# A change to a kernel

A Trainium2 kernel in raw Bass. Each change is traced through the code before it is run; then its result is given, and at the end why.

## The inputs

From the reference program:

~~~python
D_MODEL = 1024
BATCH = 1
SEQ = 1024
DEPTH = 1
HEAD_DIM = 64
N_Q_HEADS = 8
N_KV_HEADS = 2
GROUP = N_Q_HEADS // N_KV_HEADS
ATTN_WIDTH = N_Q_HEADS * HEAD_DIM
KV_WIDTH = N_KV_HEADS * HEAD_DIM
WINDOW = 128
BLOCK = 128
ROPE_THETA = 10000.0
LRU_WIDTH = D_MODEL // 2
LRU_HEADS = 8
LRU_BLOCK = LRU_WIDTH // LRU_HEADS
LRU_C = 8.0
CONV_WIDTH = 4
N_EXPERTS = 32
TOP_K = 4
D_EXPERT = D_MODEL
SWIGLU_LIMIT = 7.0
SWIGLU_ALPHA = 1.702
MOE_CHUNK = 128
NORM_EPS = 1e-6
NEG_INF = -1e30
IN_SPLITS = (ATTN_WIDTH, KV_WIDTH, KV_WIDTH, LRU_WIDTH, LRU_WIDTH, D_MODEL, D_MODEL)
IN_WIDTH = sum(IN_SPLITS)
kernel_name = "hybrid_swa_sink_rglru_moe_block"
_drawn_inputs = setup_inputs
def setup_inputs(seed: int = 0) -> dict:
    key = jax.random.key(seed)
    ks = jax.random.split(key, 24)
    f32 = jnp.float32
    nrm = lambda k, shape, scale: jax.random.normal(k, shape, f32) * scale
    a0 = jax.random.uniform(ks[9], (DEPTH, LRU_WIDTH), f32, 0.9, 0.999)
    s0 = a0 ** (1.0 / LRU_C)
    lru_lambda = jnp.log(s0) - jnp.log1p(-s0)
    return {
        "x": nrm(ks[0], (BATCH, SEQ, D_MODEL), 1.0),
        "positions": jnp.broadcast_to(jnp.arange(SEQ, dtype=jnp.int32), (BATCH, SEQ)),
        "norm_mix_g": 1.0 + nrm(ks[1], (DEPTH, D_MODEL), 0.02),
        "w_in": nrm(ks[2], (DEPTH, D_MODEL, IN_WIDTH), D_MODEL ** -0.5),
        "conv_w": nrm(ks[3], (DEPTH, CONV_WIDTH, LRU_WIDTH), CONV_WIDTH ** -0.5),
        "conv_b": nrm(ks[4], (DEPTH, LRU_WIDTH), 0.01),
        "w_rg": nrm(ks[5], (DEPTH, LRU_HEADS, LRU_BLOCK, LRU_BLOCK), LRU_BLOCK ** -0.5),
        "b_rg": nrm(ks[6], (DEPTH, LRU_WIDTH), 0.01),
        "w_ig": nrm(ks[7], (DEPTH, LRU_HEADS, LRU_BLOCK, LRU_BLOCK), LRU_BLOCK ** -0.5),
        "b_ig": nrm(ks[8], (DEPTH, LRU_WIDTH), 0.01),
        "lru_lambda": lru_lambda,
        "attn_sinks": nrm(ks[10], (DEPTH, N_Q_HEADS), 0.5),
        "w_attn_o": nrm(ks[11], (DEPTH, ATTN_WIDTH, D_MODEL), ATTN_WIDTH ** -0.5),
        "w_lru_o": nrm(ks[12], (DEPTH, LRU_WIDTH, D_MODEL), LRU_WIDTH ** -0.5),
        "w_out": nrm(ks[13], (DEPTH, D_MODEL, D_MODEL), D_MODEL ** -0.5),
        "norm_ffn_g": 1.0 + nrm(ks[14], (DEPTH, D_MODEL), 0.02),
        "w_router": nrm(ks[15], (DEPTH, D_MODEL, N_EXPERTS), D_MODEL ** -0.5),
        "b_router": nrm(ks[16], (DEPTH, N_EXPERTS), 0.01),
        "w_gate_up": nrm(ks[17], (DEPTH, N_EXPERTS, D_MODEL, 2 * D_EXPERT), D_MODEL ** -0.5),
        "b_gate_up": nrm(ks[18], (DEPTH, N_EXPERTS, 2 * D_EXPERT), 0.01),
        "w_down": nrm(ks[19], (DEPTH, N_EXPERTS, D_EXPERT, D_MODEL), D_EXPERT ** -0.5),
        "b_down": nrm(ks[20], (DEPTH, N_EXPERTS, D_MODEL), 0.01),
        "norm_final_g": 1.0 + nrm(ks[21], (D_MODEL,), 0.02),
    }
def setup_inputs(seed=0):
    import zlib
    import numpy as np
    out = dict(_drawn_inputs(seed))
    spreads = {}
    factors = {'b_rg': 22.093,
     'b_ig': 7.015,
     'attn_sinks': 8.0,
     'b_gate_up': 8.0,
     'b_down': 8.0,
     'norm_final_g': 7.556}
    for name, (base, spread) in spreads.items():
        noise = np.random.default_rng([zlib.crc32(name.encode()), seed]).standard_normal(out[name].shape)
        drawn = base * np.exp(spread * noise) if base else spread * noise
        out[name] = __import__('jax').numpy.asarray(drawn.astype(out[name].dtype))
    for name, factor in factors.items():
        out[name] = (out[name] * factor).astype(out[name].dtype)
    return out
~~~

## The kernel

This version passes the check below. Parts that the changes do not touch are left out, as marked.

~~~python
import concourse.bass as bass
from concourse import mybir
from contextlib import ExitStack
import math
SEQ, D = 1024, 1024
P = 128
NT = SEQ // P
KD = D // P
HALF = 512
N_Q, N_KV, HD = 8, 2, 64
GROUP = N_Q // N_KV
QW, KVW, LW = N_Q * HD, N_KV * HD, D // 2
LM = LW // P
# ... lines 14 to 20 left out
QUART = P // TAIL
QC = D // QUART
UNIT = KD * HALF
SHIFT = 4
SUBS = 24
NBUF = 4
TAIL_ROWS_AT, TAIL_GU_AT, TAIL_ACT_AT, NEXT_ROWS_AT = 13, 16, 21, 20
ACT_T = (12, 18)
FILL = 16
OBUF = 3
BRANCH = [("x", m, th) for th in range(2) for m in range(LM)]
for q, m in enumerate((0, 2)):
    BRANCH += [("y", q, 0)] + [(g, m_, th) for m_ in (m, m + 1) for g in ("r", "i") for th in range(2)]
BRANCH += [("y", m, 0) for m in (2, 3)] + [("y", m, 1) for m in range(LM)]
IN_ORDER = ("x", "y", "kv", "q")
FAR = 4096
# ... lines 37 to 43 stand in the diff
MAGIC = 12582912.0
def hybrid_decoder_block(nc, x, positions, norm_mix_g, w_in, conv_w, conv_b, w_rg, b_rg, w_ig, b_ig,
                         lru_lambda, attn_sinks, w_attn_o, w_lru_o, w_out, norm_ffn_g, w_router, b_router,
                         w_gate_up, b_gate_up, w_down, b_down, norm_final_g, inv_freq, out):
    f32, bf16, i32, u32 = mybir.dt.float32, mybir.dt.bfloat16, mybir.dt.int32, mybir.dt.uint32
    ALU, ACT = mybir.AluOpType, mybir.ActivationFunctionType
    AX = mybir.AxisListType.X
    ds = bass.ds
    h2_rows = nc.dram_tensor("h2_rows", [SEQ, D], f32, kind="Internal").ap()
    acc_rows = nc.dram_tensor("acc_rows", [SEQ, D], f32, kind="Internal").ap()
    slot_tab = nc.dram_tensor("slot_tab", [NE * SEQ + P, 4], i32, kind="Internal").ap()
    x_t = x[0].rearrange("(t p) d -> t p d", p=P)
    out_t = out[0].rearrange("(t p) d -> t p d", p=P)
    h2_t = h2_rows.rearrange("(t p) d -> t p d", p=P)
# ... lines 58 to 61 left out
    OFF_GL = OFF_GA + D
    w_out_v = w_out[0].rearrange("(k p) n -> p k n", p=P)
    wgu_v = w_gate_up[0].rearrange("e (k p) n -> p e k n", p=P)
    wdn_v = w_down[0].rearrange("e (k p) n -> p e k n", p=P)
    ctx = ExitStack()
    with ctx:
        def sb(name, shape, dt=f32):
            return ctx.enter_context(nc.sbuf_tensor(name, shape, dt))
        def sem(name):
            return ctx.enter_context(nc.semaphore(name))
        f32r = mybir.dt.float32r
        def sub_unit(n):
            if n < 16:
                return n // 4, 2 * (n % 4)
            return 4 + (n - 16) // 2 % 2, 4 * ((n - 16) // 4) + 2 * (n % 2)
        def next_base():
# ... lines 78 to 89 stand in the diff
        w_lo = over("w_lo", [P, NBUF, 2 * HALF], at_ring, 3 * UNIT)
        rows_hi, rows_lo = over("rows_hi", [P, D], at_m, 5632), over("rows_lo", [P, D], at_m, 5632 + D)
        act_hi, act_lo = over("act_hi", [P, D], at_a, A_COLS - 2 * D), over("act_lo", [P, D], at_a, A_COLS - D)
        def half_slot(n, count=1):
            return ring[:, n * UNIT // 2:(n + count) * UNIT // 2]
        def unit_view(ap, k):
            return ap.rearrange("p (k n) -> p k n", k=k)
        def f32r_view(name, slot_, shape):
            return nc.alloc_sbuf_tensor_at(name, [P] + shape, f32r, offset=at_ring + 4 * int(slot_ * UNIT))
        hT_hi, hT_lo = f32r_view("hT_hi", 4, [KD, SEQ]), f32r_view("hT_lo", 6, [KD, SEQ])
        lruT = unit_view(half_slot(0, 2), LM)
        wxr_sb, wyr_sb = unit_view(half_slot(0, 2), KD), unit_view(half_slot(2, 2), KD)
        wxr_lo, wyr_lo = f32r_view("wxr_lo", 0, [KD, LW]), f32r_view("wyr_lo", 1, [KD, LW])
        wxr_hi, wyr_hi = f32r_view("wxr_hi", 2, [KD, LW]), f32r_view("wyr_hi", 3, [KD, LW])
        wkv_sb, wkv_lo = unit_view(half_slot(4), KD), f32r_view("wkv_lo", 2, [KD, 2 * KVW])
        wkv_hi = f32r_view("wkv_hi", 2.5, [KD, 2 * KVW])
        wq_sb = unit_view(region_m[:, 0:UNIT], KD)
        wq_lo, wq_hi = (nc.alloc_sbuf_tensor_at(n, [P, KD, QW], f32r, offset=at_m + 4 * UNIT * q) for q, n in enumerate(("wq_lo", "wq_hi")))
        wao_sb, wlo_sb = unit_view(half_slot(4, 2), GROUP), unit_view(half_slot(6, 2), LM)
        wao_lo, wlo_lo = f32r_view("wao_lo", 2, [GROUP, D]), f32r_view("wlo_lo", 3, [LM, D])
# ... lines 110 to 112 left out
        mask_first = sb("mask_first", [P, 2 * P])[:]
        xin = unit_view(region_m[:, 0:NT * D], NT)
        xr = unit_view(region_m[:, 0:LM * (SEQ + 3)], LM)
        xc = unit_view(region_m[:, LM * (SEQ + 3):LM * (SEQ + 3) + LM * SEQ], LM)
        merged = unit_view(region_m[:, 0:KD * SEQ], KD)
        rows_g = [region_m[:, 0:D], region_m[:, 2 * D:3 * D]]
        yrow = [region_m[:, D:2 * D], region_m[:, 3 * D:4 * D]]
        rows_tg = region_m[:, 4 * D:5 * D]
        rowsT_tail = region_m[:, 5120:5120 + KD * TAIL]
        actT_tail = region_m[:, 5376:5376 + 2 * P]
        sel_cur = region_m[:, 7680:7680 + P].bitcast(bf16).rearrange("p (u s) -> p u s", u=2)
        igate = unit_view(region_s[:, :], LM)
# ... lines 125 to 128 left out
        gfin = region_s[:, 3 * SEQ:4 * SEQ]
        at = [0]
        def take(n):
            at[0] += n
            assert at[0] <= A_COLS, at[0]
            return region_a[:, at[0] - n:at[0]]
        qk = take((N_Q + N_KV) * HD).rearrange("p (h d) -> p h d", d=HD)
        ropa = take((N_Q + N_KV) * HD // 2).rearrange("p (h d) -> p h d", d=HD // 2)
        ropb = take((N_Q + N_KV) * HD // 2).rearrange("p (h d) -> p h d", d=HD // 2)
        qT = take(GROUP * P).rearrange("p (h q) -> p h q", h=GROUP)
        kT = take(4 * P)
        vrow = take(4 * P).rearrange("p (b d) -> p b d", b=4)
        prob = [take(GROUP * 2 * P).rearrange("p (h k) -> p h k", h=GROUP) for _ in range(N_KV)]
        pT = [take(2 * GROUP * P), half_slot(3)[:, 0:2 * GROUP * P]]
        prob_last = half_slot(3)[:, 2 * GROUP * P:4 * GROUP * P].rearrange("p (h k) -> p h k", h=GROUP)
        bd = pT[0].rearrange("p (g m n) -> p g m n", g=2, m=LM)
        cos, sin = (take(NT * 32).rearrange("p (t d) -> p t d", t=NT) for _ in range(2))
        squares, ang, turn = region_a[:, 0:D], unit_view(region_a[:, D:D + NT * 32], NT), unit_view(region_a[:, D + NT * 32:D + 2 * NT * 32], NT)
        a2 = prob[0].rearrange("p h k -> p (h k)")
        at[0] = 0
        sgate = [[take(HALF) for _ in range(2)] for _ in range(2)]
        def pieces(name, count, width):
            col = at[0]
            take(count * width)
            return [over(f"{name}{n}", [P, width], at_a, col + n * width)[:] for n in range(count)]
        g_hi = [over(f"g_hi{n}", [P, 2 * P], at_m, 7 * SEQ + n * 2 * P)[:] for n in range(2)]
        o_hi, o_lo = pieces("o_hi", OBUF, HALF), pieces("o_lo", OBUF, HALF)
        ow_hi = pieces("ow_hi", 2 * GROUP, P)
        bstage = half_slot(4, 2)[:, 0:3 * D]
        wo_lo = [over(f"wo_lo{q}", [P, UNIT], at_ring, (4 + q) * UNIT) for q in range(2)]
        wo_hi = [over(f"wo_hi{q}", [P, UNIT], at_ring, (6 + q) * UNIT) for q in range(2)]
        m_hi = [over(f"m_hi{q}", [P, KD, P], at_s, 1536 + q * D) for q in range(2)]
        m_lo = over("m_lo", [P, KD, SEQ], at_m, 0)
        at[0] = 0
        xb = [take(D), take(D)]
        h2 = [take(D), take(D)]
        h2T, gffn = take(D), take(D)
        logit = take(NT * NE).rearrange("p (t e) -> p t e", t=NT)
        top_v = take(NT * 8).rearrange("p (t k) -> p t k", t=NT)
        top_i = take(NT * 8).bitcast(u32).rearrange("p (t k) -> p t k", t=NT)
# ... lines 169 to 175 stand in the diff
        def scratch(n):
            d_at[0] += n
            return ring[:, d_at[0] - n:d_at[0]]
        entry = scratch(NT * TOPK * 4).bitcast(i32).rearrange("p (t k w) -> p t k w", t=NT, k=TOPK)
        slot_i = scratch(NT * TOPK).bitcast(i32).rearrange("p (t k) -> p t k", t=NT)
        mask_b = scratch(NE * NT // 2).bitcast(bf16).rearrange("p (t e) -> p t e", t=NT)
        oh4 = scratch(NT * TOPK * NE).rearrange("p (t k e) -> p t k e", t=NT, k=TOPK)
        at_slot = scratch(NT * NE).rearrange("p (t e) -> p t e", t=NT)
        slot_f = scratch(NT * TOPK).rearrange("p (t k) -> p t k", t=NT)
        top_f = scratch(NT * 8).rearrange("p (t k) -> p t k", t=NT)
        gate4 = scratch(NT * TOPK).rearrange("p (t k) -> p t k", t=NT)
        gsum = scratch(NT)
        cnt, nch, cinc, cexc, ended, begun, oh_c = (scratch(NE) for _ in range(7))
        tab_c = scratch(4)
        tab_f = scratch(8 * NJ)[0:1].rearrange("p (q j) -> p q j", q=8)
        fin = [ring[:, t * D:(t + 1) * D] for t in range(NT)]
        fjunk = ring[:, NT * D:(NT + 1) * D]
        ident = sb("ident", [P, P])
        mask = sb("mask", [P, 2 * P])
        wrt = sb("wrt", [P, KD, NE])
        ones_b, tri_b = sb("ones_b", [P, P], bf16), sb("tri_b", [P, P], bf16)
        iota_e = sb("iota_e", [P, NE])
        one_column = sb("one_column", [P, 2])
        iota_p, eps = (one_column[:, n:n + 1] for n in range(2))
        iota_t = sb("iota_t", [P, NT])
        brt = sb("brt", [P, NE])
        gmix = sb("gmix", [P, KD])
        pos_i, pos_f = sb("pos_i", [P, NT], i32), sb("pos_f", [P, NT])
        freq = sb("freq", [P, HD // 2])
        convw, convb = sb("convw", [P, CONV, LM]), sb("convb", [P, LM])
        brg, big, lam = sb("brg", [P, LM]), sb("big", [P, LM]), sb("lam", [P, LM])
        clam = sb("clam", [P, 6, LM])
        sink = sb("sink", [P, N_Q])
        ssq, rms, rinv = sb("ssq", [P, 3, NT]), sb("rms", [P, 3, NT]), sb("rinv", [P, 3, NT])
        mx, negm, sume, esink, rden = (sb(n, [P, N_Q]) for n in ("mx", "negm", "sume", "esink", "rden"))
        step_table = sb("step_table", [P, NJ], i32)
        ends = sb("ends", [P, 1], i32)
        meta, meta_t = (sb(n, [P, 2, 4], i32) for n in ("meta", "meta_t"))
        add_at = sb("add_at", [P, 2], i32)
        quart = sb("quart", [P, 1], i32)
        eq = sb("eq", [P, NE], bf16)
        fill = sb("fill", [P, FILL, 4], i32)
        psum = ctx.enter_context(nc.psum_tensor("psum", [P, 8 * HALF], f32))
        def bank(n, count=1):
            return psum[:, n * HALF:(n + count) * HALF]
# ... lines 221 to 259 left out
        sel_ready, gsig_done, glu_step, act_done, actT_mm, actT_done, y_done, added = (
            sem(n) for n in ("sel_ready", "gsig_done", "glu_step", "act_done", "actT_mm", "actT_done", "y_done", "added"))
        trowsT_mm, trowsT_done, tgate_mm, tup_mm, tgsig_done, tglu_step, tact_done, tactT_mm, tactT_done, tdown_mm, ty_done, tadded = (
            sem(n) for n in ("trowsT_mm", "trowsT_done", "tgate_mm", "tup_mm", "tgsig_done", "tglu_step", "tact_done",
# ... lines 264 to 273 left out
        def wait_reg(eng, signal, value):
            eng.wait_ge(signal, value)
            eng.sem_inc(reg_seen)
# ... lines 277 to 280 left out
        def _(sp):
# ... lines 282 to 305 left out
            sp.wait_ge(scan_done, LM)
# ... lines 307 to 323 left out
            sp.dma_start(wo_sb[0], w_out_v[:, :, 0:HALF]).then_inc(wo_in[0], 16)
            sp.wait_ge(gate_mm, KD * KD)
            sp.dma_start(wo_sb[1], w_out_v[:, :, HALF:D]).then_inc(wo_in[1], 16)
            sp.wait_ge(o_mm, 16 * KD)
            def unit(i, e):
                col = (0, D, HALF, D + HALF, 0, HALF)[i]
                src = wgu_v if i < 4 else wdn_v
                s_ = src[:, e, :, col:col + HALF] if isinstance(e, int) else (
                    src[:, ds(e, 1), :, col:col + HALF].rearrange("p a k n -> p (a k) n"))
# ... lines 333 to 345 left out
            with sp.Fori(0, MAXS) as j:
                _, _, tail, before, more, _, e_next = load_step(sp, j)
                with sp.If(more > 0):
                    for i in range(NU):
                        wait_reg(sp, unit_mm[i], j + 1)
                        if i in (0, 1):
                            wait_reg(sp, (tgate_mm, tup_mm)[i], before + tail + 1)
                        if i == 4:
                            wait_reg(sp, tdown_mm, before + tail + 1)
# ... lines 355 to 357 left out
            _, _, _, tails, _, _, _ = load_step(sp, total)
# ... lines 359 to 369 left out
        def _(pe):
# ... lines 371 to 384 left out
            def branch(n):
# ... lines 386 to 388 left out
                cols, toks = slice(m * P, (m + 1) * P), slice(th * HALF, (th + 1) * HALF)
# ... lines 390 to 471 left out
            def values(b):
# ... lines 473 to 480 left out
                for kb in range(2):
                    for g in range(N_KV):
                        last = mm(value_bank(b)[64 * g:64 * g + 64, :], vrow[:, (b + kb) % 4, 64 * g:64 * g + 64],
                                  pT[g][:, kb * HALF:(kb + 1) * HALF], start=(kb == 0), stop=(kb == 1))
# ... lines 485 to 489 left out
            def gate_piece(n):
# ... lines 491 to 496 left out
                for q in range(2):
                    cols = slice(q * P, (q + 1) * P)
                    for th in range(2):
                        mm(gate_bank(th, q), hi[:, cols], hT_hi[:, k, th * HALF:(th + 1) * HALF], start=first, stop=False)
                    for th in range(2):
                        mm(gate_bank(th, q), hi[:, cols], hT_lo[:, k, th * HALF:(th + 1) * HALF], start=False, stop=False)
                    for th in range(2):
                        last = mm(gate_bank(th, q), lo[:, cols], hT_hi[:, k, th * HALF:(th + 1) * HALF], start=False, stop=final)
# ... lines 505 to 537 left out
            pe.wait_ge(lru_done, LM)
# ... lines 539 to 582 left out
            for t in range(NT + 3):
                if t < NT:
# ... lines 585 to 587 left out
                    for half in range(2):
                        for k in range(KD):
# ... lines 590 to 592 left out
                            right = slice(k * HALF, (k + 1) * HALF)
# ... lines 594 to 625 left out
            BIAS_COL = (0, D, HALF, D + HALF, 2 * D, 2 * D + HALF)
            with pe.Fori(0, MAXS // 2) as pair:
                for u in range(2):
                    j = pair * 2 + u
                    with pe.If(j < total):
                        _, _, tail, before, more, _, _ = load_step(pe, j)
# ... lines 632 to 634 left out
                        def piece(n):
# ... lines 636 to 639 left out
                            for q in range(2):
                                ks = slice((k0 + q) * P, (k0 + q + 1) * P)
                                wh = w_hi[:, buf, q * HALF:(q + 1) * HALF]
# ... lines 643 to 645 left out
                            for q in range(2):
                                last = mm(bank(i), hi[:, (k0 + q) * P:(k0 + q + 1) * P], w_lo[:, buf, q * HALF:(q + 1) * HALF],
                                          start=False, stop=False)
                            last.then_inc(sub_mm, 1)
                            if k0 + 2 == KD:
                                if i == 0:
                                    pe.wait_ge(sel_ready, j + 1)
                                bias(bank(i), i, 0, HALF, P).then_inc(unit_mm[i], 1)
                        def tail_product(dst, units, stat_of):
                            for k in range(KD):
                                for q in range(QUART):
                                    i, c = units[q // 2], QC * (q % 2)
                                    mm(dst[TAIL * q:TAIL * (q + 1), :], stat_of(k), wu[i][:, k, c:c + QC], start=(k == 0), stop=False)
                            for q in range(QUART):
                                last = bias(dst[TAIL * q:TAIL * (q + 1), :], units[q // 2], QC * (q % 2), QC, TAIL)
                            return last
                        pe.wait_ge(rows_lo_done, j + 1)
                        for n in range(SUBS):
                            if n in ACT_T:
                                half = ACT_T.index(n)
                                pe.wait_ge(act_done, j * 2 + half + 1)
                                for k in range(4):
                                    last = tr(bank(2 * half)[:, k * P:(k + 1) * P], act_rows[half][:, k * P:(k + 1) * P], ident[:])
                                last.then_inc(actT_mm, 1)
                            if n == 12:
                                wait_reg(pe, ty_done, before + 1)
                            if n == TAIL_ROWS_AT:
                                with pe.If(tail > 0):
                                    wait_reg(pe, trows_in, before * 16 + 16)
# ... lines 675 to 681 left out
                            if n == TAIL_GU_AT:
                                with pe.If(tail > 0):
                                    wait_reg(pe, trowsT_done, before + 1)
                                    rows_of = lambda k: rowsT_tail[:, k * TAIL:(k + 1) * TAIL]
                                    tail_product(bank(1)[:, 0:QC], (0, 2), rows_of).then_inc(tgate_mm, 1)
                                    tail_product(bank(0)[:, 0:QC], (1, 3), rows_of).then_inc(tup_mm, 1)
# ... lines 688 to 691 left out
                            if n == TAIL_ACT_AT:
                                with pe.If(tail > 0):
                                    wait_reg(pe, tact_done, before + 1)
                                    for half in range(2):
                                        last = tr(bank(3)[:, half * P:(half + 1) * P], tail_act[:, half * P:(half + 1) * P], ident[:])
                                    last.then_inc(tactT_mm, 1)
                            piece(n)
                        with pe.If(tail > 0):
                            wait_reg(pe, tactT_done, before + 1)
                            acts_of = lambda k: actT_tail[:, (k % 2) * P + TAIL * (k // 2):(k % 2) * P + TAIL * (k // 2 + 1)]
                            tail_product(bank(3)[:, QC:2 * QC], (4, 5), acts_of).then_inc(tdown_mm, 1)
                        pe.nop()
        @block.scalar
        def _(act):
# ... lines 706 to 708 left out
            def square(t):
# ... lines 710 to 712 left out
                act.activation(rms[:, 0, t:t + 1], ssq[:, 0, t:t + 1], ACT.Sqrt, bias=eps[:], scale=1.0 / D).then_inc(rms_done, 1)
# ... lines 714 to 721 left out
            def branch_copy(n):
                kind, m, th = BRANCH[n]
                act.wait_ge(branch_mm, n + 1)
                if kind in ("r", "i"):
                    dst = xr[:, m, 3 + th * HALF:3 + (th + 1) * HALF] if kind == "r" else igate[:, m, th * HALF:(th + 1) * HALF]
                    act.activation(dst, bank(4 + n % 4), ACT.Sigmoid, bias=(brg if kind == "r" else big)[:, m:m + 1]).then_inc(branch_out, 1)
                else:
                    dst = xr[:, m, 3 + th * HALF:3 + (th + 1) * HALF] if kind == "x" else lruT[:, m, th * HALF:(th + 1) * HALF]
# ... lines 730 to 749 left out
            def decay(m):
                act.wait_ge(ix_done, m + 1)
                act.activation(xc[:, m, :], xr[:, m, 3:3 + SEQ], ACT.Exp, scale=clam[:, 5, m:m + 1]).then_inc(expa_done, 1)
                act.wait_ge(expa_done, 2 * m + 1)
                act.activation(xr[:, m, 3:3 + SEQ], xr[:, m, 3:3 + SEQ], ACT.Tanh, scale=clam[:, 5, m:m + 1]).then_inc(expa_done, 1)
# ... lines 755 to 761 left out
            for m in range(LM):
                act.wait_ge(om_done, m + 1)
                act.activation(xr[:, m, 3:3 + SEQ], xr[:, m, 3:3 + SEQ], ACT.Sqrt, scale=-1.0).then_inc(sqrt_done, 1)
# ... lines 765 to 774 left out
            for m in range(LM):
# ... lines 776 to 802 left out
            def oT_out(b):
                if b == 0:
                    act.wait_ge(lru_done, LM)
# ... lines 806 to 837 left out
            def out_high(p_):
# ... lines 839 to 844 left out
                act.activation(o_hi[p_ % OBUF], (oT, lruT)[q][:, k, th * HALF:(th + 1) * HALF], ACT.Copy).then_inc(o_hi_done, 1)
# ... lines 846 to 870 left out
            def wo_high(q):
# ... lines 872 to 875 left out
                cols = slice((q % 4) * D, (q % 4 + 1) * D)
# ... lines 877 to 893 left out
            for t in range(NT):
# ... lines 895 to 900 left out
                act.activation(rms[:, 1, t:t + 1], ssq[:, 1, t:t + 1], ACT.Sqrt, bias=eps[:], scale=1.0 / D).then_inc(rms_done, 1)
# ... lines 902 to 912 left out
            def high(n, j):
# ... lines 914 to 917 left out
                act.activation(w_hi[:, n % NBUF, :], place[i][:, k0 * HALF:(k0 + 2) * HALF], ACT.Copy).then_inc(hi_done, 1)
# ... lines 919 to 927 left out
            with act.Fori(0, MAXS // 2) as pair:
                for u in range(2):
                    j = pair * 2 + u
                    with act.If(j < total):
                        _, _, tail, before, more, _, _ = load_step(act, j)
                        def sigmoid(half):
                            act.wait_ge(unit_mm[2 * half], j + 1)
                            act.activation(gsig[half], bank(2 * half), ACT.Sigmoid, scale=ALPHA).then_inc(gsig_done, 1)
                        def actT_out(half):
                            act.wait_ge(actT_mm, j * 2 + half + 1)
                            act.activation(act_hi[:, half * HALF:(half + 1) * HALF], bank(2 * half), ACT.Copy).then_inc(actT_done, 1)
                        def output(half):
                            act.wait_ge(unit_mm[4 + half], j + 1)
                            act.activation(yrow[u][:, half * HALF:(half + 1) * HALF], bank(4 + half), ACT.Copy,
                                           scale=meta[:, u, 1:2].bitcast(f32)).then_inc(y_done, 1)
                        for n in range(NBUF, SUBS):
# ... lines 944 to 952 stand in the diff
                                    act.activation(rowsT_tail, bank(7)[:, 0:KD * TAIL], ACT.Copy).then_inc(trowsT_done, 1)
                            if n == 19:
                                with act.If(tail > 0):
                                    wait_reg(act, tgate_mm, before + 2)
                                    act.activation(tail_sig, bank(1)[:, 0:QC], ACT.Sigmoid, scale=ALPHA).then_inc(tgsig_done, 1)
                            if n == 20:
                                actT_out(1)
                        with act.If(tail > 0):
                            wait_reg(act, tactT_mm, before + 1)
                            act.activation(actT_tail, bank(3)[:, 0:2 * P], ACT.Copy).then_inc(tactT_done, 1)
                        with act.If(more > 0):
                            wait_reg(act, rowsT_mm, j + 2)
                            rowsT_out()
# ... lines 966 to 974 left out
                        with act.If(tail > 0):
                            wait_reg(act, tdown_mm, before + 2)
                            wait_reg(act, tadded, before * 16 + 16)
                            act.activation(yrow_t, bank(3)[:, QC:2 * QC], ACT.Copy,
                                           scale=meta_t[:, u, 1:2].bitcast(f32)).then_inc(ty_done, 1)
                        act.nop()
            for t in range(NT):
# ... lines 982 to 984 left out
                act.activation(rms[:, 2, t:t + 1], ssq[:, 2, t:t + 1], ACT.Sqrt, bias=eps[:], scale=1.0 / D).then_inc(rms_done, 1)
        @block.gpsimd
        def _(pool):
            g = nc.gpsimd
            steps = [0]
            def then(ins):
                steps[0] += 1
                ins.then_inc(pool_step, 1)
                pool.wait_ge(pool_step, steps[0])
# ... lines 994 to 1032 left out
            tab_rows = slot_tab[0:NE * SEQ].rearrange("(n p r) w -> n p r w", p=P, r=FILL)
            for n in range(NE * SEQ // (P * FILL)):
                g.dma_start(tab_rows[n], fill[:]).then_inc(filled, 16)
            for m in range(LM):
# ... lines 1037 to 1039 left out
            for q in range(3):
                g.dma_start(bstage[32 * q:32 * q + 32, 0:2 * D], b_gate_up[0]).then_inc(bias_in, 16)
                g.dma_start(bstage[32 * q:32 * q + 32, 2 * D:3 * D], b_down[0]).then_inc(bias_in, 16)
            pool.wait_ge(merged_done, 2 * KD)
            g.dma_start(gffn, norm_ffn_g[0][None, :].to_broadcast([P, D])).then_inc(gffn_in, 16)
# ... lines 1045 to 1051 left out
            def scatter(t):
                pool.wait_ge(slot_done, t + 1)
                for k in range(TOPK):
                    g.indirect_dma_start(out=slot_tab, out_offset=bass.IndirectOffsetOnAxis(ap=slot_i[:, t, k:k + 1], axis=0),
                                         in_=entry[:, t, k, :], in_offset=None, bounds_check=NE * SEQ - 1,
                                         oob_is_err=False).then_inc(scattered, 16)
            pool.wait_ge(entry_built, 2)
            pool.wait_ge(filled, 16 * (NE * SEQ // (P * FILL)))
# ... lines 1060 to 1075 left out
            chunks = slot_tab[0:NE * SEQ].rearrange("(c s) w -> c s w", s=P)
            quarters = slot_tab[P:].rearrange("(c s) w -> c s w", s=TAIL)
            def gather(u):
                g.indirect_dma_start(out=rows_g[u], out_offset=None, in_=h2_rows,
                                     in_offset=bass.IndirectOffsetOnAxis(ap=meta[:, u, 0:1], axis=0),
                                     bounds_check=SEQ - 1, oob_is_err=False).then_inc(rows_in[u], 16)
            def tail_rows(u, e, c):
                for q in range(QUART):
                    g.dma_start(meta_t[TAIL * q:TAIL * (q + 1), u, :],
                                quarters[ds(e * (SEQ // TAIL) + c * QUART, 1)].rearrange("a s w -> (a s) w")).then_inc(tmeta_in, 16)
            def tail_gather(u, nth):
                wait_reg(pool, tmeta_in, nth * (16 * QUART) + 16 * QUART)
                g.tensor_tensor(out=add_at[:, u:u + 1], in0=meta_t[:, u, 2:3], in1=quart[:], op=ALU.add).then_inc(add_at_done, 1)
                g.indirect_dma_start(out=rows_tg[0:TAIL], out_offset=None, in_=h2_rows,
                                     in_offset=bass.IndirectOffsetOnAxis(ap=meta_t[0:TAIL, u, 0:1], axis=0),
                                     bounds_check=SEQ - 1, oob_is_err=False).then_inc(trows_in, 16)
            g.dma_start(meta[:, 0, :], chunks[0]).then_inc(meta_in, 16)
            for half in (slice(0, HALF), slice(HALF, 3 * QC), slice(3 * QC, D)):
                signal = tadded if half.start == 3 * QC else added
# ... lines 1095 to 1099 left out
            _, _, tail, _, _, _, _ = load_step(pool, 0)
# ... lines 1101 to 1104 left out
            with pool.Fori(0, MAXS // 2) as pair:
                for u in range(2):
                    j = pair * 2 + u
                    with pool.If(j < total):
                        _, _, tail, before, more, t_next, _ = load_step(pool, j)
                        e_next, c_next, _, _, _, _, _ = load_step(pool, j + 1)
                        wait_reg(pool, added, j * 16 + 32)
                        wait_reg(pool, tadded, before * 16 + 16)
                        with pool.If(more > 0):
                            g.dma_start(meta[:, 1 - u, :], chunks[ds(e_next * (SEQ // P) + c_next, 1)].rearrange("a s w -> (a s) w")).then_inc(meta_in, 16)
# ... lines 1115 to 1118 left out
                            with pool.If(t_next > 0):
                                with pool.If(tail > 0):
                                    wait_reg(pool, trowsT_mm, before + 1)
                                tail_gather(1 - u, before + tail)
                            pool.nop()
                        wait_reg(pool, y_done, j * 2 + 3)
                        g.indirect_dma_start(out=acc_rows, out_offset=bass.IndirectOffsetOnAxis(ap=meta[:, u, 0:1], axis=0),
                                             in_=yrow[u], in_offset=None, bounds_check=SEQ - 1, oob_is_err=False,
                                             compute_op=ALU.add).then_inc(added, 16)
                        with pool.If(tail > 0):
                            wait_reg(pool, add_at_done, before + 1)
                            wait_reg(pool, ty_done, before + 2)
                            g.indirect_dma_start(out=acc_rows.rearrange("t (q c) -> (t q) c", q=QUART),
                                                 out_offset=bass.IndirectOffsetOnAxis(ap=add_at[:, u:u + 1], axis=0),
                                                 in_=yrow_t, in_offset=None, bounds_check=SEQ * QUART - 1, oob_is_err=False,
                                                 compute_op=ALU.add).then_inc(tadded, 16)
                        pool.nop()
        @block.vector
        def _(dve):
            v = nc.vector
            steps = [0]
            def then(ins):
                steps[0] += 1
                ins.then_inc(dve_step, 1)
                dve.wait_ge(dve_step, steps[0])
# ... lines 1144 to 1176 left out
            def conv(m):
                dve.wait_ge(branch_out, 5 + m)
                then(v.tensor_scalar(xc[:, m, :], xr[:, m, 3:3 + SEQ], convw[:, 3, m:m + 1], convb[:, m:m + 1], ALU.mult, ALU.add))
                for c in (2, 1, 0):
                    ins = v.scalar_tensor_tensor(out=xc[:, m, :], in0=xr[:, m, c:c + SEQ], scalar=convw[:, c, m:m + 1],
                                                 in1=xc[:, m, :], op0=ALU.mult, op1=ALU.add)
# ... lines 1183 to 1186 left out
            for m in range(LM):
                conv(m)
            dve.wait_ge(clam_exp, 2)
            then(v.tensor_scalar(clam[:, 3, :], clam[:, 1, :], 2.0, None, ALU.add))
# ... lines 1191 to 1194 left out
            for q in range(9, 0, -1):
                then(v.scalar_tensor_tensor(out=clam[:, 4, :], in0=clam[:, 4, :], scalar=1.0 / (2 * q + 1), in1=clam[:, 3, :],
                                            op0=ALU.add, op1=ALU.mult))
            then(v.scalar_tensor_tensor(out=clam[:, 4, :], in0=clam[:, 4, :], scalar=1.0, in1=clam[:, 1, :], op0=ALU.add, op1=ALU.mult))
            then(v.tensor_scalar(clam[:, 2, :], clam[:, 2, :], 0.0, -LRU_C, ALU.max, ALU.mult))
            v.scalar_tensor_tensor(out=clam[:, 5, :], in0=clam[:, 4, :], scalar=-2.0 * LRU_C, in1=clam[:, 2, :],
                                   op0=ALU.mult, op1=ALU.add).then_inc(clam_done, 1)
# ... lines 1202 to 1205 left out
            for dst, quarter in ((sin, 0.0), (cos, 0.25)):
                then(v.tensor_scalar(turn, ang, 1.0 / (2 * 3.141592653589793), quarter, ALU.mult, ALU.add))
                then(v.tensor_scalar(turn, turn, MAGIC, None, ALU.add))
                then(v.tensor_scalar(turn, turn, MAGIC, None, ALU.subtract))
                src = ang
                for c in TWO_PI_PARTS:
                    then(v.scalar_tensor_tensor(out=dst, in0=turn, scalar=-c, in1=src, op0=ALU.mult, op1=ALU.add))
                    src = dst
                pi = 3.1415925
                then(v.tensor_scalar(dst, dst, quarter * 2 * 3.141592653589793, pi, ALU.add, ALU.min))
# ... lines 1216 to 1222 left out
            for m in range(LM):
# ... lines 1224 to 1227 left out
                v.scalar_tensor_tensor(out=xr[:, m, 3:3 + SEQ], in0=a2, scalar=1.0, in1=xr[:, m, 3:3 + SEQ],
                                       op0=ALU.add, op1=ALU.mult).then_inc(om_done, 1)
            for m in range(LM):
                dve.wait_ge(sqrt_done, m + 1)
                then(v.tensor_tensor(out=xr[:, m, 3:3 + SEQ], in0=xr[:, m, 3:3 + SEQ], in1=igate[:, m, :], op=ALU.mult))
                v.tensor_tensor_scan(igate[:, m, :], xc[:, m, :], xr[:, m, 3:3 + SEQ], 0.0, ALU.mult, ALU.add).then_inc(scan_done, 1)
# ... lines 1234 to 1240 left out
            def rope(b, heads, mm_done, rope_done):
# ... lines 1242 to 1254 left out
                v.tensor_tensor(out=qk[:, heads, 32:64], in0=pa, in1=pb, op=ALU.add).then_inc(rope_done, 1)
# ... lines 1256 to 1260 left out
            def score_scale(b, g):
# ... lines 1262 to 1264 left out
                v.scalar_tensor_tensor(out=prob_of(b, g), in0=bank(2 + 2 * g, 2).rearrange("p (h k) -> p h k", h=GROUP),
                                       scalar=HD ** -0.5, in1=bc((mask[:] if b else mask_first)[:, None, :], [P, GROUP, 2 * P]),
                                       op0=ALU.mult, op1=ALU.add).then_inc(score_read, 1)
            def score_max(b, g):
# ... lines 1269 to 1273 left out
                v.tensor_tensor(out=esink[:, hs], in0=sink[:, hs], in1=negm[:, hs], op=ALU.add).then_inc(negm_done, 1)
            def normalise(b, g):
                hs = slice(GROUP * g, GROUP * (g + 1))
                dve.wait_ge(exp_done, 2 * b + g + 1)
                then(v.tensor_tensor(out=rden[:, hs], in0=sume[:, hs], in1=esink[:, hs], op=ALU.add))
# ... lines 1279 to 1286 left out
            def wo_low(q):
                half, cols = q // 4, slice((q % 4) * D, (q % 4 + 1) * D)
                dve.wait_ge(wo_hi_done, q + 1)
                v.tensor_tensor(out=wo_lo[half][:, cols], in0=wo_sb[half].rearrange("p k n -> p (k n)")[:, cols],
                                in1=wo_hi[half][:, cols].bitcast(f32), op=ALU.subtract).then_inc(wo_lo_done, 1)
            def weight_low(r):
                j, k, q = r // 8, r // 2 % 4, r % 2
                cols = slice(j * P, (j + 1) * P)
                dve.wait_ge(ow_hi_done, r + 1)
                v.tensor_tensor(out=(wao_lo, wlo_lo)[q][:, k, cols], in0=(wao_sb, wlo_sb)[q][:, k, cols],
                                in1=ow_hi[r % 8].bitcast(f32), op=ALU.subtract)
            def out_low(p_):
                r, th = p_ // 2, p_ % 2
                k, q = r // 2 % 4, r % 2
                dve.wait_ge(o_hi_done, p_ + 1)
                v.tensor_tensor(out=o_lo[p_ % OBUF], in0=(oT, lruT)[q][:, k, th * HALF:(th + 1) * HALF],
                                in1=o_hi[p_ % OBUF].bitcast(f32), op=ALU.subtract).then_inc(o_lo_done, 1)
# ... lines 1304 to 1309 stand in the diff
                if j == 2:
                    v.tensor_copy(bias3[32:64, :], bstage[32:64, :])
                    then(v.tensor_copy(bias3[64:96, :], bstage[64:96, :]))
                if j == 3:
                    then(v.tensor_tensor(out=bstage[64:96, :], in0=bstage[64:96, :], in1=bias3[64:96, :], op=ALU.subtract))
                if j == 4:
                    v.tensor_copy(bias3[64:96, :], bstage[64:96, :]).then_inc(bias_done, 1)
                    dve.wait_ge(bias_done, 1)
            rope_kv(0)
            rope_q(0)
            lru_out(0)
            lru_out(1)
            for s in range(1, NT + 1):
                b = s - 1
# ... lines 1324 to 1343 left out
            for j in range(KD):
# ... lines 1345 to 1358 left out
                for th in range(2):
                    dve.wait_ge(o_mm, 16 * j + 12 + th + 1)
                    dve.wait_ge(sgate_done, 4 * j + 2 * th + 2)
                    mg = merged[:, j, th * HALF:(th + 1) * HALF]
# ... lines 1363 to 1365 left out
                    v.tensor_tensor(out=mg, in0=mg, in1=sgate[th][1], op=ALU.add).then_inc(merged_done, 1)
            def top(t):
                dve.wait_ge(logit_mm, t + 1)
                v.tensor_tensor(out=logit[:, t, :], in0=bank(6)[:, 0:NE], in1=brt[:], op=ALU.add).then_inc(logit_done, 1)
# ... lines 1370 to 1380 left out
            def place_rows(t):
# ... lines 1382 to 1387 left out
                v.scalar_tensor_tensor(out=at_slot[:, t, :], in0=iota_e[:], scalar=float(SEQ), in1=bank(7)[:, 0:NE],
                                       op0=ALU.mult, op1=ALU.add).then_inc(rank_read, 1)
                dve.wait_ge(rank_read, t + 1)
                then(v.tensor_tensor(out=oh4[:, t], in0=oh4[:, t], in1=bc(at_slot[:, t, None, :], [P, TOPK, NE]), op=ALU.mult))
                then(v.tensor_reduce(out=slot_f[:, t, :], in_=oh4[:, t], axis=AX, op=ALU.add))
# ... lines 1393 to 1402 left out
            for t in range(NT):
                dve.wait_ge(wo_mm, t + 1)
                dve.wait_ge(xb_in[t % 2], 16 * (t // 2 + 1))
                v.tensor_tensor(out=xb[t % 2], in0=bank(2 * (t % 2), 2), in1=xb[t % 2], op=ALU.add).then_inc(x2_done, 1)
# ... lines 1407 to 1427 left out
            for q in range(1, SEQ // P):
                then(v.scalar_tensor_tensor(out=nch, in0=cnt, scalar=float(P * q + TAIL), in1=nch, op0=ALU.is_gt, op1=ALU.add))
            then(v.memset(cexc, 0.0))
            then(v.tensor_tensor_scan(cinc, nch, cexc, 0.0, ALU.add, ALU.add))
# ... lines 1432 to 1434 left out
            then(v.tensor_reduce(out=tab_c[:, 0:1], in_=ended, axis=AX, op=ALU.add))
# ... lines 1436 to 1443 left out
            then(v.tensor_reduce(out=tab_c[:, 2:3], in_=begun, axis=AX, op=ALU.add))
            then(v.scalar_tensor_tensor(out=tab_c[:, 2:3], in0=tab_c[:, 1:2], scalar=-float(P), in1=tab_c[:, 2:3],
                                        op0=ALU.mult, op1=ALU.add))
# ... lines 1447 to 1456 left out
            then(v.tensor_tensor_scan(upto, short, zero, 0.0, ALU.add, ALU.add))
            then(v.tensor_tensor(out=upto, in0=upto, in1=short, op=ALU.subtract))
            then(v.scalar_tensor_tensor(out=word, in0=chunk, scalar=32.0, in1=expert, op0=ALU.mult, op1=ALU.add))
            for part, unit_ in ((short, 256.0), (upto, 512.0), (again, 32768.0)):
                then(v.scalar_tensor_tensor(out=word, in0=part, scalar=unit_, in1=word, op0=ALU.mult, op1=ALU.add))
            for part, unit_ in ((short, 65536.0), (expert, 131072.0)):
                then(v.scalar_tensor_tensor(out=word[:, now], in0=part[:, later], scalar=unit_, in1=word[:, now],
                                            op0=ALU.mult, op1=ALU.add))
# ... lines 1465 to 1470 left out
            def low(n, j):
                i, k0 = sub_unit(n)
                dve.wait_ge(hi_done, j * SUBS + n + 1)
                v.tensor_tensor(out=w_lo[:, n % NBUF, :], in0=place[i][:, k0 * HALF:(k0 + 2) * HALF],
                                in1=w_hi[:, n % NBUF, :].bitcast(f32), op=ALU.subtract).then_inc(lo_done, 1)
            def rows_low():
                v.tensor_tensor(out=rows_lo[:], in0=bank(6, 2), in1=rows_hi[:].bitcast(f32),
                                op=ALU.subtract).then_inc(rows_lo_done, 1)
            selector(0, 0)
            dve.wait_ge(rowsT_done, 1)
            rows_low()
            for n in range(NBUF):
                low(n, 0)
            with dve.Fori(0, MAXS // 2) as pair:
                for u in range(2):
                    j = pair * 2 + u
                    with dve.If(j < total):
# ... lines 1488 to 1514 stand in the diff
                                            in1=act_hi[:, half * HALF:(half + 1) * HALF].bitcast(f32),
                                            op=ALU.subtract).then_inc(act_lo_done, 1)
                        for n in range(NBUF, SUBS):
                            low(n, j)
                            if n == 4:
                                selector(1 - u, e_next)
                            if n == 9:
# ... lines 1522 to 1532 stand in the diff
                                    tail_glu_part()
                            if n == 20:
                                actT_low(1)
                        with dve.If(more > 0):
                            dve.wait_ge(rowsT_done, j + 2)
                            rows_low()
                            for n in range(NBUF):
                                low(n, j + 1)
                        dve.nop()
            for t in range(NT):
                dve.wait_ge(rms_done, 2 * NT + t + 1)
                v.reciprocal(rinv[:, 2, t:t + 1], rms[:, 2, t:t + 1]).then_inc(rinv_done, 1)
                dve.wait_ge(rinv_done, 2 * NT + t + 1)
# ... lines 1546 to 1550 left out
def kernel(**inputs):
# ... lines 1552 to 1561 left out
    half = HD // 2
# ... lines 1563 to 1566 left out
    args.append(nc.dram_tensor("out_0_dram", (1, SEQ, D), _mybir.dt.float32, kind="ExternalOutput").ap())
# ... lines 1568 to 1570 left out
~~~

## The check

Each version is built for the chip and then run in the instruction-level simulator with its race detector on. The run must end, and the outputs must be finite and agree with the reference within bounds. A version can fail by a data race, a semaphore race, a deadlock, NaN or inf, wrong values, a read of memory that it has not written, or a refusal by the build. The simulator fills memory that was never written with NaN and refuses most reads of bytes that still belong to an earlier tile.

## Change 1, to the kernel above

~~~diff
--- before.py
+++ after.py
@@ -37,7 +37,7 @@
 NEG_INF = -1e30
 LRU_C = 8.0
 LIMIT, ALPHA = 7.0, 1.702
-SIG_LIMIT = 1.0 / (1.0 + math.exp(-LIMIT * ALPHA))
+GLU_LIMIT = LIMIT / (1.0 + math.exp(-LIMIT * ALPHA))
 EPS = 1e-6
 A_COLS = 6528
 TWO_PI_PARTS = (6.28125, 0.00193500518798828125, 3.0199159819562e-07)
@@ -78,12 +78,12 @@
             return -(-nc.sbuf_base // 32) * 32
         at_ring = next_base()
         ring = sb("ring", [P, SLOTS * UNIT])
-        at_m = next_base()
-        region_m = sb("region_m", [P, LM * (SEQ + 3) + LM * SEQ])
         at_s = next_base()
         region_s = sb("region_s", [P, LM * SEQ])
         at_a = next_base()
         region_a = sb("region_a", [P, A_COLS])
+        at_m = next_base()
+        region_m = sb("region_m", [P, LM * (SEQ + 3) + LM * SEQ])
         def over(name, shape, base, col):
             return nc.alloc_sbuf_tensor_at(name, shape, f32r, offset=base + 4 * col)
         w_hi = over("w_hi", [P, NBUF, 2 * HALF], at_ring, 2 * UNIT)
@@ -169,7 +169,7 @@
         at[0] = 0
         gsig = [take(HALF) for _ in range(2)]
         act_rows = [take(HALF) for _ in range(2)]
-        glu = take(HALF)
+        glu = [take(HALF) for _ in range(2)]
         tail_sig, tail_act, tail_glu, yrow_t = (take(QC) for _ in range(4))
         assert at[0] <= A_COLS - 2 * D
         d_at = [3 * UNIT]
@@ -944,9 +944,10 @@
                             high(n, j)
                             if n == 8:
                                 sigmoid(0)
+                            if n == 13:
+                                sigmoid(1)
                             if n == 16:
                                 actT_out(0)
-                                sigmoid(1)
                             if n == 17:
                                 with act.If(tail > 0):
                                     wait_reg(act, trowsT_mm, before + 1)
@@ -1304,6 +1305,7 @@
             def bias_part(j):
                 if j == 0:
                     dve.wait_ge(bias_in, 96)
+                    then(v.tensor_scalar(bstage[0:96, D:2 * D], bstage[0:96, D:2 * D], 1.0, None, ALU.add))
                     then(v.tensor_copy(bias3[0:96, :], bstage[0:96, :]))
                 if j == 1:
                     then(v.tensor_tensor(out=bstage[0:96, :], in0=bstage[0:96, :], in1=bias3[0:96, :], op=ALU.subtract))
@@ -1488,27 +1490,21 @@
                         _, _, tail, before, more, _, e_next = load_step(dve, j)
                         def gate_part(half):
                             dve.wait_ge(gsig_done, j * 2 + half + 1)
-                            v.tensor_scalar(gsig[half], gsig[half], SIG_LIMIT, None, ALU.min).then_inc(glu_step, 1)
-                            dve.wait_ge(glu_step, j * 6 + 3 * half + 1)
-                            v.scalar_tensor_tensor(out=glu, in0=bank(2 * half), scalar=LIMIT, in1=gsig[half],
-                                                   op0=ALU.min, op1=ALU.mult).then_inc(glu_step, 1)
+                            v.tensor_tensor(out=glu[half], in0=bank(2 * half), in1=gsig[half], op=ALU.mult).then_inc(glu_step, 1)
                         def up_part(half):
                             dve.wait_ge(unit_mm[2 * half + 1], j + 1)
-                            v.tensor_scalar(act_rows[half], bank(2 * half + 1), LIMIT, -LIMIT, ALU.min, ALU.max).then_inc(glu_step, 1)
-                            dve.wait_ge(glu_step, j * 6 + 3 * half + 3)
-                            v.scalar_tensor_tensor(out=act_rows[half], in0=act_rows[half], scalar=1.0, in1=glu,
-                                                   op0=ALU.add, op1=ALU.mult).then_inc(act_done, 1)
+                            v.tensor_scalar(act_rows[half], bank(2 * half + 1), LIMIT + 1.0, 1.0 - LIMIT, ALU.min, ALU.max).then_inc(glu_step, 1)
+                            dve.wait_ge(glu_step, j * 4 + 2 * half + 2)
+                            v.scalar_tensor_tensor(out=act_rows[half], in0=glu[half], scalar=GLU_LIMIT, in1=act_rows[half],
+                                                   op0=ALU.min, op1=ALU.mult).then_inc(act_done, 1)
                         def tail_glu_part():
                             wait_reg(dve, tgsig_done, before + 1)
-                            v.tensor_scalar(tail_sig, tail_sig, SIG_LIMIT, None, ALU.min).then_inc(tglu_step, 1)
-                            wait_reg(dve, tglu_step, before * 3 + 1)
-                            v.scalar_tensor_tensor(out=tail_glu, in0=bank(1)[:, 0:QC], scalar=LIMIT, in1=tail_sig,
-                                                   op0=ALU.min, op1=ALU.mult).then_inc(tglu_step, 1)
+                            v.tensor_tensor(out=tail_glu, in0=bank(1)[:, 0:QC], in1=tail_sig, op=ALU.mult).then_inc(tglu_step, 1)
                             wait_reg(dve, tup_mm, before + 2)
-                            v.tensor_scalar(tail_act, bank(0)[:, 0:QC], LIMIT, -LIMIT, ALU.min, ALU.max).then_inc(tglu_step, 1)
-                            wait_reg(dve, tglu_step, before * 3 + 3)
-                            v.scalar_tensor_tensor(out=tail_act, in0=tail_act, scalar=1.0, in1=tail_glu,
-                                                   op0=ALU.add, op1=ALU.mult).then_inc(tact_done, 1)
+                            v.tensor_scalar(tail_act, bank(0)[:, 0:QC], LIMIT + 1.0, 1.0 - LIMIT, ALU.min, ALU.max).then_inc(tglu_step, 1)
+                            wait_reg(dve, tglu_step, before * 2 + 2)
+                            v.scalar_tensor_tensor(out=tail_act, in0=tail_glu, scalar=GLU_LIMIT, in1=tail_act,
+                                                   op0=ALU.min, op1=ALU.mult).then_inc(tact_done, 1)
                         def actT_low(half):
                             dve.wait_ge(actT_done, j * 2 + half + 1)
                             v.tensor_tensor(out=act_lo[:, half * HALF:(half + 1) * HALF], in0=bank(2 * half),
@@ -1522,11 +1518,11 @@
                                 gate_part(0)
                             if n == 11:
                                 up_part(0)
+                            if n == 13:
+                                gate_part(1)
                             if n == 16:
                                 actT_low(0)
                             if n == 17:
-                                gate_part(1)
-                            if n == 18:
                                 up_part(1)
                             if n == 19:
                                 with dve.If(tail > 0):
~~~

### Trace

1. Hunks in order.
- `SIG_LIMIT` becomes `GLU_LIMIT = LIMIT / (1 + exp(-LIMIT*ALPHA))`.
- `region_m` and `at_m` move behind `region_a`, so `at_s`, `at_a` and `at_m` change value.
- `glu` becomes two HALF pieces, and the four tail buffers move up 512 columns in `region_a`.
- ACT: `sigmoid(1)` moves from n == 16 to n == 13 (bank 2, `gsig[1]`, `gsig_done`).
- DVE `bias_part(0)`: adds 1.0 to `bstage[0:96, D:2*D]`, one more `then`.
- DVE `gate_part`, `up_part`, `tail_glu_part`: new arithmetic, with `glu_step` at 4 per step and `tglu_step` at 2 per tail.
- DVE: `gate_part(1)` moves from 17 to 13 and `up_part(1)` from 18 to 17.

2. Is the gate arithmetic the same function? Before: `min(g,7) * min(sig(ag), SIG_LIMIT)`. Sigmoid is increasing, so this is `c*sig(a*c)` with c = min(g,7). After: `min(g*sig(ag), GLU_LIMIT)`. For g > 0 the product increases and equals GLU_LIMIT (about 7) at g = 7, so the clamp acts exactly for g > 7. For g < 0 the product is a small negative number and untouched. With g = 10 both give 7*sig(11.9), and with g = -3 both give -3*sig(-5.1). The functions are equal.

3. Is the up side equal? Before: `clamp(up,-7,7) + 1`. After: PSUM holds up+1, clamped by `LIMIT + 1.0` = 8 and `1.0 - LIMIT` = -6, so min 8 then max -6. With up = 9 both give 8, and with up = -9 both give -6. This needs the +1 on every up column and on no gate column. `BIAS_COL = (0, D, HALF, D + HALF, ...)` and `col = (0, D, HALF, D + HALF, 0, HALF)[i]` put units 1 and 3 (up) at D:2D, and `bstage[.., 0:2*D]` is `b_gate_up` in that layout. Columns D:2D are exactly the up bias; `2*D:3*D` (down) stays out.

4. Does the three-way split of the bias count the 1.0 once? Partitions 0:32, 32:64 and 64:96 all hold the same copy. All get +1 before `bias3[0:96] = bstage`, then `bstage -= bias3` over all 96, then 32:64 and 64:96 copy the residue, then 64:96 subtracts again and copies. The parts are hi(b+1), the residue's hi, and the residue of that, which sum to b+1. The 1.0 enters once. The tail's `bias(...)` is called with the same unit columns, so the tail's clamp at 8 and -6 matches as well.

5. Who writes `bstage[0:96, D:2D]` before the new read? The three Pool DMAs of `b_gate_up[0]` cover 32 partitions each, and with the three `b_down` ones they give 6*16 = 96, which `dve.wait_ge(bias_in, 96)` awaits in full. The new op sits in `then`, so the next copy waits its own `dve_step`. The operand is one SBUF tensor with start partition 0, and legal. Any outside user of an absolute `dve_step` value would be in left-out lines; none is printed.

6. Space in `region_a`: gsig 1024, act_rows 1024, glu 1024. With rowsT_tail spanning 5120 to 5376 = KD*TAIL, TAIL = 32, QUART = 4 and QC = 256, so the tail buffers take 1024. The total is 4096 against 6528 - 2048 = 4480, and the assert holds. `act_hi` starts at 4480, clear of `yrow_t` at 3840:4096. The columns newly used, 3584:4096, belonged to `h2[1]` (3072:4096). Its earlier users are the norm phase. The tail buffers are first written after PE's tail product, which needs rows gathered from `h2_rows`, so it comes after that phase's stores as far as printed lines show.

7. The region move. Do views depend on neighbours? Each uses its own base: `wq_hi` ends at column 8192, `m_lo` at 8192, `g_hi` at 7680 and `rows_lo` at 7680, inside the 8204 of `region_m`. `m_hi` ends at 3584 in `region_s` (4096), and `ow_hi` is in `at_a`. `region_s` is 16384 bytes and `region_a` 26112, both multiples of 32, so the three bases stay aligned as `next_base` computes. The odd 32816-byte size now sits last and is padded afterwards instead of before `region_s`. The total hardly moves.

8. `glu_step` by hand. Step j on DVE: `gate_part(0)` gives 4j+1, `up_part(0)` 4j+2 and its wait is `j*4 + 0 + 2`; `gate_part(1)` at 13 gives 4j+3, `up_part(1)` 4j+4 and its wait is `j*4 + 2 + 2`. At j = 0 the waits are 2 and 4, at j = 5 they are 22 and 24, and a last step j = 40 gives 162 and 164. Only DVE increments. Each wait covers both the `glu[half]` write and the `act_rows[half]` write, so the same-engine read-after-write hazard named in the Trainium skill's VectorE page is closed. Tail: two increments, wait `before*2 + 2`; for before = 0 it is 2, for before = 3 it is 8. It covers both inputs too.

9. Can `sigmoid(1)` at 13 hang? It waits `unit_mm[2] >= j+1`. Unit 2 is n = 8..11, finished by piece(11). ACT has already issued high(11), high(12) and high(13). DVE reaches low(11) before `up_part(0)`, which wants `unit_mm[1]` (piece 7). Piece 11 comes before the PE's n == 12 wait on `act_done`, so it depends on neither moved part. DVE at 13 waits `gsig_done >= 2j+2`, which follows piece 11. The PE's transposes at 12 want `act_done >= 2j+1`, supplied at DVE n == 11. No cycle arises.

10. `up_part(1)` at 17 waits `unit_mm[3]`, piece 15. Its lo(15) is issued earlier and hi(15) as well. If tail > 0, the PE at 16 waits `trowsT_done`, issued by ACT at 17 after `high(17)` and `actT_out(0)`; neither waits for `up_part(1)`. PE n == 18 then takes `act_done >= 2j+2`. This closes.

11. Do banks stay exclusive? Bank 2: piece(11) write, ACT read, then DVE read after `gsig_done`, then PE transposes at 18 only after `act_done` 2j+2, which is in DVE order behind both. While ACT and DVE read bank 2, the PE works in banks 3, 0 or 7. Bank 3 is read by `up_part(1)` after `unit_mm[3]`, and the PE's next write there (n == 21) follows n == 18. The tail's bank 0 write at 16 against `actT_low(0)` rests on lines left out, and the edit moves neither side.

12. Write-after-read for buffers. `gsig[1]` in step j+1 is written after `unit_mm[2] >= j+2`, which follows the PE's n == 18 wait of step j on `act_done`, behind the DVE read. `glu[half]` is private to DVE, with awaited ops between. `act_rows[1]` is rewritten after `actT_low(1)` of step j waited `actT_done`, which follows the transposes. `tail_sig` is no longer written by DVE, which removes an access; `tail_act` is rewritten after `tup_mm` of the next tail, past `tactT_mm` in PE order.

13. Operand rules: `tensor_tensor` takes bank(2*half) from PSUM and `gsig` from SBUF, so one PSUM tensor input only. `scalar_tensor_tensor` has both in SBUF, all fp32 and starting at partition 0. These are legal.

14. Weighing: the arithmetic is equal, the counts agree, and the earlier sigmoid depends only on piece 11. The riskiest new access is `gate_part(1)` at n == 13 reading bank 2 and `gsig[1]`, closed by `dve.wait_ge(gsig_done, j * 2 + half + 1)` and, on the far side, `pe.wait_ge(act_done, j * 2 + half + 1)`. The forecast is a pass, with the remaining doubt in left-out lines.

Verdict before the run: it passes the check (chance of passing: 90 in 100).

### Result

The version passed the check. It also gave the right result on a Trainium2 chip.

## Why change 1 passed

A near version failed with a data race:

~~~text
RaceCondition: Single-core race (core 0)
WRITE(region_a) without proper synchronization with prior op READ(region_a) which is DVE instruction #877, but this WRITE is only synchronized with DVE instructions through #876.
[cut]
~~~

From that version to this one:

~~~diff
--- before.py
+++ after.py
@@ -170,5 +170,5 @@
         gsig = [take(HALF) for _ in range(2)]
         act_rows = [take(HALF) for _ in range(2)]
-        glu = take(HALF)
+        glu = [take(HALF) for _ in range(2)]
         tail_sig, tail_act, tail_glu, yrow_t = (take(QC) for _ in range(4))
         assert at[0] <= A_COLS - 2 * D
@@ -1491,10 +1491,10 @@
                         def gate_part(half):
                             dve.wait_ge(gsig_done, j * 2 + half + 1)
-                            v.tensor_tensor(out=glu, in0=bank(2 * half), in1=gsig[half], op=ALU.mult).then_inc(glu_step, 1)
+                            v.tensor_tensor(out=glu[half], in0=bank(2 * half), in1=gsig[half], op=ALU.mult).then_inc(glu_step, 1)
                         def up_part(half):
                             dve.wait_ge(unit_mm[2 * half + 1], j + 1)
                             v.tensor_scalar(act_rows[half], bank(2 * half + 1), LIMIT + 1.0, 1.0 - LIMIT, ALU.min, ALU.max).then_inc(glu_step, 1)
                             dve.wait_ge(glu_step, j * 4 + 2 * half + 2)
-                            v.scalar_tensor_tensor(out=act_rows[half], in0=glu, scalar=GLU_LIMIT, in1=act_rows[half],
+                            v.scalar_tensor_tensor(out=act_rows[half], in0=glu[half], scalar=GLU_LIMIT, in1=act_rows[half],
                                                    op0=ALU.min, op1=ALU.mult).then_inc(act_done, 1)
                         def tail_glu_part():
~~~

The weakest place is `gate_part(1)` at n == 13. `up_part(0)` at n == 11 ends in a `scalar_tensor_tensor` that reads the glu buffer. That op increments only `act_done`, and no DVE wait covers it before n == 13. The `glu_step` wait before it covers its inputs, not the op itself. `gsig_done` follows piece 11 and ACT, and does not prove that this read has ended.

With one `glu`, the product at n == 13 writes bytes that the read may still be using. The message fits: a WRITE of `region_a` is ordered only through #876, while the READ is #877. Likely #876 is the `tensor_scalar` that `glu_step` awaits, and #877 is the `scalar_tensor_tensor` after it. The message names no buffer. The deciding rule is the message's: a write by a Vector compute op still needs synchronization with an earlier Vector compute op's read of the same bytes, though both are on the same queue. The Trainium skill's VectorE page states the hazard only for a read after a write.

`glu = [take(HALF) for _ in range(2)]` gives each half its own columns. `glu[0]` is next written in step j+1, after `actT_low(0)` has waited `actT_done`, which follows the PE's `act_done` wait. The kernel before the change shared one `glu` safely because `gate_part(1)` stood at n == 17, behind that same `actT_low(0)` wait at n == 16.

The trace in hindsight. The forecast was right. Steps 2 to 4, 8 and 9 carried it: equal arithmetic, one added 1.0, waits 4j+2 and 4j+4, and a sigmoid that needs only piece 11. The decisive risk got one clause, in step 12: "`glu[half]` is private to DVE, with awaited ops between". It names neither the read in `up_part(0)` nor `actT_done` as the closing wait, and being private to one engine would not have saved a single `glu`. Step 14 ranked bank 2 and `gsig[1]` first instead. Steps 5, 6 and 11 leaned on left-out lines, and MAXS is not printed, so j = 40 in step 8 is only an example. The simulator pass settles those doubts for the checked run, and the chip gave the right result.

To carry over. When a Vector op that writes a shared scratch buffer is moved earlier, find the last read of that buffer and a wait that covers the reading op itself, or an explicit drain; a wait covering only that op's inputs does not order the next write. If the move jumps over the wait that did so, the halves need separate buffers, or a new wait or an explicit drain before the moved write.
